# A change to a kernel

A Trainium2 kernel in raw Bass. Each change is traced through the code before it is run; then its result is given, and at the end why.

## The inputs

From the reference program:

~~~python
D_MODEL = 2048
BATCH = 1
SEQ = 256
DEPTH = 2
GRID_W = 64
N_MIXERS = 2
HEAD_DIM = 128
A_HEADS = 16
A_KV_HEADS = 4
ROPE_THETA = 10000.0
A_Q_BLOCK = 128
A_QKV_WIDTH = (A_HEADS + 2 * A_KV_HEADS) * HEAD_DIM
B_GROUPS = ((128, 1), (512, 4), (2048, 16))
B_HEADS_PER_GROUP = 8
B_Q_BLOCK = 64
B_WIDTH = len(B_GROUPS) * B_HEADS_PER_GROUP * HEAD_DIM
B_QKV_WIDTH = 3 * B_WIDTH
REL_BUCKETS = 32
REL_MAX_DISTANCE = 1024
D_FF = 5632
CONV_WIDTH = 3
EPS = 1e-6
NEG_INF = -1e30
N_A_LAYERS = (DEPTH + 1) // 2
N_B_LAYERS = DEPTH // 2
N_MIXERS_2 = 4
GROUP_WIDTH = D_MODEL // N_MIXERS_2
MIX_WIDTH = N_MIXERS_2 * GROUP_WIDTH
N_HEADS = GROUP_WIDTH // HEAD_DIM
Q_BLOCK = 128
RMS_EPS = 1e-6
NEG_INF_2 = -1e30
CMP_LEN = 32
CMP_STRIDE = 16
CMP_HIDDEN = HEAD_DIM
SEL_LEN = 64
SEL_TOPN = 16
WINDOW = 512
FORCED_BONUS = 1e6
MLA_Q_RANK = 384
MLA_KV_RANK = 128
MLA_NOPE = 128
MLA_ROPE = 64
MLA_V = 128
IN_WIDTH = sum(width for _, width in IN_SPLITS)
_drawn_inputs = setup_inputs
def setup_inputs(seed=0):
    out = dict(first_inputs(seed))
    for name, value in second_inputs(seed + 1).items():
        if name != "x":
            out[name + "_2"] = value
    return out
def setup_inputs(seed=0):
    import zlib
    import numpy as np
    out = dict(_drawn_inputs(seed))
    spreads = {}
    factors = {'a_q_gain': 8.0,
     'a_k_gain': 8.0,
     'mix_norm': 6.259,
     'conv_b': 3.063,
     'post_norm_g_2': 2.674,
     'nsa_cmp_pos_k_2': 55.004,
     'nsa_cmp_pos_v_2': 7.559,
     'mla_q_norm_g_2': 8.0,
     'mla_kv_norm_g_2': 8.0}
    for name, (base, spread) in spreads.items():
        noise = np.random.default_rng([zlib.crc32(name.encode()), seed]).standard_normal(out[name].shape)
        drawn = base * np.exp(spread * noise) if base else spread * noise
        out[name] = jnp.asarray(drawn.astype(out[name].dtype))
    for name, factor in factors.items():
        out[name] = (out[name] * factor).astype(out[name].dtype)
    return out
~~~

## The kernel

This version passes the check below. Parts that the changes do not touch are left out, as marked.

~~~python
from contextlib import ExitStack
import concourse.bass as bass
import numpy as np
from concourse import mybir
F32 = mybir.dt.float32
F32R = mybir.dt.float32r
ALU = mybir.AluOpType
ACT = mybir.ActivationFunctionType
AX_X = mybir.AxisListType.X
P = 128
TB = 2
S = TB * P
# ... lines 13 to 109 left out
def make_core(nc, w, ctx):
# ... lines 111 to 118 left out
    c.psum = ctx.enter_context(nc.psum_tensor("bank", [P, 8, 512], F32))
    c.bank = [c.psum[:, i, :] for i in range(8)]
# ... lines 121 to 128 left out
    c.spare = nc.alloc_sbuf_tensor_at("spare", [P, 2 * KT * S], F32, offset=nc.sbuf_base - 8 * KT * S)
# ... lines 130 to 187 left out
def three(pe, out, lh, ll, rh, rl, start, stop, skip=False):
    pe.matmul(out, lh, rh, start=start, stop=False, skip_group_check=skip)
    pe.matmul(out, lh, rl, start=False, stop=False, skip_group_check=skip)
    return pe.matmul(out, ll, rh, start=False, stop=stop, skip_group_check=skip)
def wide_high(c, pe, u, banks, k0):
    pe.wait_ge(c.w_high, u + 1)
    wh = split_view(c, u)[0]
    for i in range(2):
        for k in range(8):
            pe.matmul(banks[:, i, :], wh[:, k, i * P:(i + 1) * P], c.h[:, k0 + k, :, :].rearrange("p a n -> p (a n)"),
                      start=k0 + k == 0, stop=False, skip_group_check=True)
def wide_low(c, pe, u, banks, k0):
    pe.wait_ge(c.w_low, u + 1)
    wl = split_view(c, u)[1]
    for i in range(2):
        for k in range(8):
            ins = pe.matmul(banks[:, i, 0:S], wl[:, k, i * P:(i + 1) * P], c.hh[:, k0 + k, :],
                            start=False, stop=k0 + k == KT - 1, skip_group_check=True)
# ... lines 206 to 213 left out
def stage(c, keep=False):
    st = ExitStack()
    c.stages += 1
    tag = f"st{c.stages}_"
    def sb(name, shape, dt=F32):
        return st.enter_context(c.nc.sbuf_tensor(tag + name, shape, dt))
    before, c.sems = c.sems, ExitStack()
# ... lines 221 to 240 left out
class Boundary:
# ... lines 242 to 312 left out
    def idle_products(self, pe, n):
        c = self.c
        pe.wait_ge(c.o_squared, 8 * self.leaves() + 4)
        for _ in range(n):
            pe.matmul(self.bank(1, 0), c.hh[:, 0, 0:P], c.h[:, 1, :, :].rearrange("p a n -> p (a n)"), start=True, stop=True,
                      skip_group_check=True)
# ... lines 319 to 414 left out
        after, ahead = self.sums(dve, 0), self.sums(dve, 1)
# ... lines 416 to 445 left out
    def enter_pe(self, pe, s):
        if self.kind == "post":
            if s == 0:
                self.idle_products(pe, 13)
# ... lines 450 to 527 left out
class Tables:
    STEPS = 6
    def __init__(self, c, consts, scratch, sem):
        self.c, self.consts, self.scratch = c, consts, scratch
        self.small_rows = c.spare[0:68, 0:2 * P].rearrange("k (i p) -> k i p", i=2)
        self.conv_rows = c.spare[0:2 * FFC, 256:256 + 8 * P].rearrange("k (i a p) -> k i a p", i=2, a=4)
        self.table = c.spare[0:33, 1280:1280 + B_GROUPS * B_HEADS]
        self.hot = c.spare[0:33, 1536:1536 + B_GROUPS * 2 * S].rearrange("r (g n) -> r g n", g=B_GROUPS)
        self.bias_rows = c.spare[0:2 * CHUNKS, 4608:4608 + P]
        self.rows = c.spare[0:B_HEADS, 3072:3072 + B_GROUPS * 2 * S].rearrange("h (g n) -> h g n", g=B_GROUPS)
# ... lines 538 to 568 left out
        c, bank = self.c, self.c.bank[7]
# ... lines 570 to 589 left out
        c, bank = self.c, self.c.bank[7]
# ... lines 591 to 622 left out
        self.before, self.scalar, self.vector, self.jobs = None, {}, {}, {}
def qkv_product(c, consts, n_groups, per_group, take, loads, make_side):
# ... lines 625 to 628 left out
    with st:
# ... lines 630 to 632 left out
        first_in, first_high, first_low, eps_set = (sem(x) for x in ("first_in", "first_high", "first_low", "eps_set"))
# ... lines 634 to 636 left out
        side = make_side(sb, sem, taken, bound)
        own, turned, cleared = (sem(x) for x in ("own", "turned", "cleared"))
        jobs = [(g, job) for g in range(n_groups) for job in side.jobs.get(g, ())]
        first_late = n_groups - (1 if side.lag < per_group else 2)
        assert all(len(side.jobs.get(g, ())) <= 4 for g in range(first_late))
        left = {}
        block = st.enter_context(c.nc.Block())
        def group_before(j):
            g, rest = divmod(j - side.lag, per_group)
            return g - 1 if rest == 0 else -1
        def take_group(dve, g):
            dve.wait_ge(c.w_used, u0 + (g + 1) * per_group)
            bound.await_root(dve)
            for t in range(TB):
                take(dve, g, c.bank[4 + 2 * (g % 2) + t], t, bound).then_inc(taken, 1)
        @block.sync
        def _(sp):
            x = c.w["x"][0].rearrange("(t p) d -> p t d", p=P)
            def load_group(g):
                sp.dma_start(c.x[:, :, g * 512:(g + 1) * 512], x[:, :, g * 512:(g + 1) * 512]).then_inc(c.x_loaded[g], 16)
            sp.dma_start(c.ident[:, :], consts["ident"]).then_inc(g_loaded, 16)
            sp.dma_start(gain_rows[:, :], c.w["mix_norm"].rearrange("l (k p) -> (l k) p", p=P)).then_inc(g_loaded, 16)
            load_group(0)
            for i in range(2):
                sp.dma_start(first_raw[:, 2 * i:2 * i + 2, :], c.units[0][:, 2 * i:2 * i + 2, :]).then_inc(
                    c.arrived[0] if i else first_in, 16)
            for g in range(1, 4):
                load_group(g)
                load_unit(c, sp, g)
            load_unit(c, sp, 4)
            preload(c, sp, loads)
            for j in range(n):
                load_unit(c, sp, u0 + j + RAW)
        @block.scalar
        def _(act):
            def side_work(g):
                if g in side.scalar:
                    side.scalar[g](act)
            def take_jobs(group):
                for i, (g, job) in enumerate(jobs):
                    if g == group:
                        act.wait_ge(turned, i + 1)
                        take_job(act, job, c.bank[i % 4]).then_inc(cleared, 1)
            for name, at in (("ffn_norm", GAIN_FFN), ("pre_norm_g_2", GAIN_PRE)):
                act.dma_start(late_rows[at - GAIN_FFN:at - GAIN_FFN + 2 * KT, :],
                              c.w[name].rearrange("l (k p) -> (l k) p", p=P)).then_inc(late_loaded, 16)
            act.dma_start(late_rows[GAIN_END - GAIN_FFN:GAIN_END - GAIN_FFN + KT, :],
                          c.w["final_norm"].rearrange("(k p) -> k p", p=P)).then_inc(late_loaded, 16)
            act.wait_ge(eps_set, 1)
            act.activation(c.stat[:, 5, 0:1], c.eps[:, 0:1], ACT.Copy)
            act.wait_ge(g_taken, 1)
            for i in range(2):
                bound.high(act, 0, i)
                act.wait_ge(c.arrived[0] if i else first_in, 16)
                act.activation(c.high[0][:, halves[i]], c.raw[0][:, halves[i]], ACT.Copy).then_inc(c.w_high if i else first_high, 1)
            bound.high(act, 1)
            split_high(c, act, u0 + 1)
            bound.high(act, 2)
            for j in range(n):
                if j < n - 1:
                    split_high(c, act, u0 + j + AHEAD)
                if j == 0:
                    bound.high(act, 3)
                if j in (1, 2):
                    bound.square(act, 2 * j - 2)
                    bound.square(act, 2 * j - 1)
                if j == 3:
                    bound.root(act)
                if j % per_group == 0:
                    side_work(j // per_group - 1)
                take_jobs(group_before(j))
            side_work(n_groups - 1)
            for g in range(first_late, n_groups):
                take_jobs(g)
        @block.vector
        def _(dve):
            chain = Chain(dve, own)
            def side_work(g, i):
                if g in side.vector and 0 <= i < len(side.vector[g]):
                    if i == 0:
# ... lines 717 to 722 stand in the diff
            dve.wait_ge(g_taken, 1)
            for i in range(2):
                bound.low(dve, 0, i)
                dve.wait_ge(c.w_high if i else first_high, 1)
                dve.tensor_tensor(c.low[0][:, halves[i]], c.raw[0][:, halves[i]], c.high[0][:, halves[i]].bitcast(F32),
                                  ALU.subtract).then_inc(c.w_low if i else first_low, 1)
            bound.low(dve, 1)
            split_low(c, dve, u0 + 1)
            bound.low(dve, 2)
            for j in range(n):
                if j == 1:
                    bound.low(dve, 3)
                if j == 3:
                    dve.wait_ge(late_turned, 1)
                    dve.tensor_copy(c.gain[:, GAIN_FFN:], c.bank[2][:, 0:5 * KT]).then_inc(late_taken, 1)
                    dve.wait_ge(late_taken, 1)
                    first = c.gain[:, GAIN_PRE:GAIN_PRE + KT]
                    dve.tensor_tensor(first, first, c.gain[:, GAIN_END:GAIN_END + KT], ALU.mult)
                if j < n - 1:
                    split_low(c, dve, u0 + j + AHEAD)
                if j == 2:
                    bound.stats(dve)
                    side.before(chain)
                side_work(j // per_group - 1, j % per_group - side.wait)
                if j % per_group == per_group - 1:
                    take_group(dve, j // per_group)
            for i in range(len(side.vector.get(n_groups - 1, ()))):
                side_work(n_groups - 1, i)
            left[n_groups - 1] = chain.n
        @block.tensor
        def _(pe):
            def transposes(group):
                for i, (g, job) in enumerate(jobs):
                    if g == group:
                        pe.wait_ge(taken, 2 * (g + 1))
                        if left[g]:
                            pe.wait_ge(own, left[g])
# ... lines 760 to 768 stand in the diff
                for k in range(2):
                    kt = 4 * (u - u0) + k0 + k
                    for t in range(TB):
                        ins = three(pe, c.bank[4 + t][:, :], c.hh[:, kt, t * P:(t + 1) * P], c.hl[:, kt, t * P:(t + 1) * P],
                                    wh[:, k0 + k, :], wl[:, k0 + k, :], kt == 0, False)
                return ins
            pe.wait_ge(first_low, 1)
            first_products(u0, 0)
            pe.wait_ge(g_taken, 1)
            bound.turn(pe, 2)
            pe.wait_ge(c.w_low, 1)
            first_products(u0, 2).then_inc(c.w_used, 1)
            pe.wait_ge(c.w_low, 2)
            bound.await_chunks(pe, 4)
            first_products(u0 + 1, 0)
            bound.turn(pe, 3)
            first_products(u0 + 1, 2).then_inc(c.w_used, 1)
            for g in range(n_groups):
                if g >= 2:
                    pe.wait_ge(taken, 2 * (g - 1))
                if g == 1:
                    pe.wait_ge(late_taken, 1)
                for q in range(0 if g else 2, per_group):
                    u = u0 + g * per_group + q
                    if g == 0 and q == 3:
                        pe.wait_ge(late_loaded, 48)
                        pe.transpose(c.bank[2][:, 0:5 * KT], late_rows[:, :], c.ident[0:5 * KT, 0:5 * KT]).then_inc(late_turned, 1)
                    transposes(group_before(g * per_group + q))
                    pe.wait_ge(c.w_low, u + 1)
                    if g == 0:
                        bound.await_chunks(pe, 4 * q)
                    wh, wl = split_view(c, u)
                    for t in range(TB):
                        out = c.bank[4 + 2 * (g % 2) + t][:, :]
                        for k in range(4):
                            kt = 4 * q + k
                            ins = three(pe, out, c.hh[:, kt, t * P:(t + 1) * P], c.hl[:, kt, t * P:(t + 1) * P],
                                        wh[:, k, :], wl[:, k, :], kt == 0, kt == KT - 1)
                    ins.then_inc(c.w_used, 1)
            for g in range(first_late, n_groups):
                transposes(g)
    c.u0 += n
def out_product(c, per_group, bound=None):
    st, sb, sem = stage(c)
    u0 = c.u0
    n = 4 * per_group
    if bound:
        bound.unit = [u0 + (g + 1) * per_group - 1 for g in range(4)]
    with st:
        block = st.enter_context(c.nc.Block())
        def group_before(j, lag):
            g, rest = divmod(j - lag, per_group)
            return g - 1 if rest == 0 and g >= 1 else None
        @block.sync
        def _(sp):
            load_steps(c, sp, n)
        @block.scalar
        def _(act):
            split_high(c, act, u0 + 1)
            for j in range(n):
                if bound and group_before(j, 1) is not None:
                    bound.high(act, group_before(j, 1))
                if bound and group_before(j, 2) is not None:
                    bound.square(act, group_before(j, 2))
                if j < n - 1:
                    split_high(c, act, u0 + j + AHEAD)
        @block.vector
        def _(dve):
            def take(g):
                dve.wait_ge(c.w_used, u0 + (g + 1) * per_group)
                for t in range(TB):
                    cols = c.x[:, t, g * 512:(g + 1) * 512]
                    dve.tensor_tensor(cols, c.bank[SUM_BANK[g] + t], cols, ALU.add)
            split_low(c, dve, u0 + 1)
            for j in range(n):
                g = group_before(j, 0)
                if g is not None:
                    if bound:
                        bound.take(dve, g)
                    else:
# ... lines 849 to 856 left out
        def _(pe):
# ... lines 858 to 873 left out
def ffn(c, layer, enter, leave, scratch=None):
    st, sb, sem = stage(c)
    with st:
# ... lines 877 to 897 left out
        u0, _, slabs, _ = parts[-1]
# ... lines 899 to 901 left out
        def _(sp):
            for u0, s0, slabs, _ in parts:
# ... lines 904 to 906 left out
        def _(act):
# ... lines 908 to 960 left out
        def _(dve):
# ... lines 962 to 1029 left out
        def _(pe):
# ... lines 1031 to 1067 left out
def turn_stage(c, jobs):
    st, sb, sem = stage(c)
    with st:
# ... lines 1071 to 1073 left out
        def _(pe):
# ... lines 1075 to 1079 left out
        def _(act):
# ... lines 1081 to 1085 left out
def attention(c, units, joint=False, make_tables=None):
# ... lines 1087 to 1091 left out
    with st:
# ... lines 1093 to 1104 left out
        if tables:
            @block.sync
            def _(sp):
# ... lines 1108 to 1116 left out
        def _(pe):
# ... lines 1118 to 1165 left out
        def _(dve):
# ... lines 1167 to 1240 left out
        def _(act):
# ... lines 1242 to 1364 left out
class MixerB:
# ... lines 1366 to 1374 left out
    def run(self, enter, leave):
# ... lines 1376 to 1378 left out
        st, _, sem = stage(c)
        with st:
# ... lines 1381 to 1388 left out
            def _(sp):
                self.sync(sp)
            @block.scalar
            def _(act):
                self.scalar(act)
            @block.vector
            def _(dve):
                self.vector(dve)
            @block.tensor
            def _(pe):
# ... lines 1399 to 1615 left out
        bank, slot = 4 + 2 * (m % 2), self.slot(m)
# ... lines 1617 to 1684 left out
        before = self.out_step(s - 1)
# ... lines 1686 to 1711 left out
class Hybrid:
# ... lines 1713 to 1825 left out
    def run(self, ends, out):
# ... lines 1827 to 1830 left out
        st, _, sem = stage(c, keep=True)
# ... lines 1832 to 1837 left out
        with st:
# ... lines 1839 to 1846 left out
            def _(sp):
# ... lines 1848 to 1856 left out
            def _(act):
# ... lines 1858 to 1862 left out
            def _(dve):
# ... lines 1864 to 1870 left out
            def _(pe):
# ... lines 1872 to 1992 left out
    def pe_heads(self, pe, s):
# ... lines 1994 to 2010 left out
        for it in self.heads:
            b = it.n % 2
            if it.value_at == s:
# ... lines 2014 to 2019 left out
                if it.kind == "cmp":
                    ins = pe.matmul(half, it.value(0), self.prob_t[0:N_CMP, b, 0:S], start=it.first, stop=it.last,
                                    skip_group_check=True)
                else:
                    pe.matmul(half, it.value(0), self.prob_t[:, b, 0:S], start=it.first, stop=False,
                              skip_group_check=True)
                    ins = pe.matmul(half[:, P:S], it.value(1), self.prob_t[:, b, 2 * P:3 * P], start=False,
                                    stop=it.last, skip_group_check=True)
# ... lines 2028 to 2056 left out
    def pe_jobs(self, pe, s):
        c, bank = self.c, self.c.bank[3]
# ... lines 2059 to 2125 left out
        if s == F0 + 10:
            begin(17)
            pe.wait_ge(self.rotated, 5)
            pe.matmul(bank[0:H2, 0:S], self.f[:, 2, 1, :], self.strict[:, P:3 * P], start=True, stop=False,
                      skip_group_check=True)
            pe.matmul(bank[0:H2, 0:P], self.f[:, 2, 0, :], self.strict[:, 0:P], start=False, stop=True,
                      skip_group_check=True).then_inc(self.jobs, 1)
# ... lines 2133 to 2154 left out
        bank = 4 + 2 * (n % 2)
# ... lines 2156 to 2172 left out
        c, bank = self.c, self.c.bank[3]
# ... lines 2174 to 2303 left out
        bank = 4 + 2 * (n % 2)
# ... lines 2305 to 2400 left out
        c, bank = self.c, self.c.bank[3]
# ... lines 2402 to 2471 left out
def scoped(c, outer, tag):
    def sb(name, shape, dt=F32):
        return outer.enter_context(c.nc.sbuf_tensor(f"{tag}_{name}", shape, dt))
# ... lines 2475 to 2570 left out
~~~

## The check

Each version is built for the chip and then run in the instruction-level simulator with its race detector on. The run must end, and the outputs must be finite and agree with the reference within bounds. A version can fail by a data race, a semaphore race, a deadlock, NaN or inf, wrong values, a read of memory that it has not written, or a refusal by the build. The simulator fills memory that was never written with NaN and refuses most reads of bytes that still belong to an earlier tile.

## Change 1, to the kernel above

~~~diff
--- before.py
+++ after.py
@@ -717,6 +717,7 @@
                         dve.wait_ge(taken, 2 * (g + 1))
                     side.vector[g][i](chain)
                 left[g] = chain.n
+            dve.memset(c.h[:, 12, :, :].bitcast(F32).rearrange("p a n -> p (a n)"), 0.0)
             dve.memset(c.eps[:, :], EPS).then_inc(eps_set, 1)
             dve.wait_ge(g_turned, 1)
             dve.tensor_copy(c.gain[:, 0:2 * KT], c.bank[6][:, 0:2 * KT]).then_inc(g_taken, 1)
@@ -760,9 +761,17 @@
                         if i >= 4:
                             pe.wait_ge(cleared, i - 3)
                         transpose_job(c, pe, job, c.bank[i % 4]).then_inc(turned, 1)
+            def idle_products(n):
+                for _ in range(n):
+                    pe.matmul(c.bank[7][:, :], c.h[:, 12, 0, 0:P], c.h[:, 12, :, :].rearrange("p a n -> p (a n)"), start=True, stop=True,
+                              skip_group_check=True)
+            pe.wait_ge(eps_set, 1)
+            idle_products(4)
             pe.wait_ge(g_loaded, 32)
             pe.transpose(c.bank[6][:, 0:2 * KT], gain_rows[:, :], c.ident[0:2 * KT, 0:2 * KT]).then_inc(g_turned, 1)
+            idle_products(6)
             bound.turn(pe, 0)
+            idle_products(9)
             bound.turn(pe, 1)
             def first_products(u, k0):
                 wh, wl = split_view(c, u)
~~~

### Trace

1. The diff, in order.
 - Hunk 1, DVE: a memset of 0.0 over `c.h[:, 12, :, :]`, viewed as F32 and flattened, before `dve.memset(c.eps[:, :], EPS).then_inc(eps_set, 1)`.
 - Hunk 2a, PE: `idle_products(n)`, a 512-column product of `c.h` slice 12 with itself into `c.bank[7]`.
 - Hunk 2b, PE: `wait_ge(eps_set, 1)` and 4 products before the `g_loaded` wait.
 - Hunk 2c, PE: 6 products after the gain transpose and 9 between `turn(pe, 0)` and `turn(pe, 1)`.

2. Shapes. `wide_high` streams `c.h[:, k0 + k, :, :].rearrange("p a n -> p (a n)")` into `banks[:, i, :]`, 512 columns wide. So a=2, n=S=256, and slice 12 holds 512 elements per partition. The memset covers all 512. The stationary `c.h[:, 12, 0, 0:P]` is 128 by 128. The output is 512 fp32, 2048 bytes, exactly one bank, which the Trainium skill's PSUM page gives as the limit. Both operands come from one tensor, so their dtypes agree. The form matches `Boundary.idle_products`.

3. Is slice 12 written before PE reads it? The memset carries no increment; the next DVE instruction carries `eps_set`. The skill's PSUM page calls the VectorE queue strict FIFO, and the VectorE page says that the next operation does not start until the pipe empties, but warns that this is no visibility fence for an immediate same-engine read. Here the reader is on PE, behind the semaphore of a whole later memset. The 512-element write is drained before that memset starts, and the increment comes at the latter's completion. The reader is thus not the immediately following operation that the warning measures. This closes on `then_inc(eps_set, 1)` plus the pipe flush.

4. Can the eps wait block? DVE reaches both memsets without any printed wait ahead of them in its stream. `eps_set` goes 0 to 1, and ACT also waits for 1; a second waiter consumes nothing. PE then waits for `g_loaded` 32, fed by two SP DMAs that wait on nothing here. DVE's `g_turned` wait follows the memsets, so there is no cycle.

5. Does zeroing slice 12 damage real activations? Chunk 3 covers kt 12 to 15. PE issues `bound.turn(pe, 3)` only after `first_products(u0 + 1, 0)`, and those products read kt 4 and 5. `first_products(u0, ...)` reads kt 0 to 3. The real slice 12 is first needed at q=3, behind `bound.await_chunks(pe, 12)`. The real writers are `bound.high(act, 3)` at j=0 and `bound.low(dve, 3)` at j=1, both after the memset.

6. Could `bound.high(act, 3)` overwrite slice 12 while an idle product still reads it? Its input is chunk 3's transposed data, which PE makes after all 19 idle products. MATMULs start and complete in program order by the TensorE page. A semaphore on turn 3 therefore covers the idle reads and, through `eps_set`, the memset. The wait inside `high` is left out, but the data cannot be taken from PSUM without it.

7. Bank 7 by hand. The gain transpose uses bank 6. `first_products` uses banks 4 and 5. Group 0 ends in 4 and 5; group 1 uses 6 and 7 and starts with kt==0, so `first_mm` clears the bank's bits and overwrites what the bank holds. Group 3 likewise restarts bank 7. Jobs use banks 0 to 3. Late gains use bank 2. The six products after the gain transpose run while DVE reads bank 6, a different bank, which the skill's collision rule permits.

8. Does `bound.turn(pe, 0)` use bank 7, with ACT reading it under the nine products? The bank map of `Boundary` is left out. Chunk 0 turned into bank 6 would meet the unread gains there, since PE has no `g_taken` wait before turn 0. One chunk is 4 × 256 fp32, two banks. The `late_taken` wait before group 1 protects bank 2, used by jobs. All of this points to banks 0 to 3, but the deciding line is not printed.

9. Operand rules. `bitcast(F32)` on the memset while the matmul probably reads F32R: zero is exact either way. Whether the builder demands an F32R-writing producer is not stated by the Trainium skill. The same `.bitcast(F32)` form appears on `c.high[0]` only as a read, so this does not settle it.

10. Do any DMAs or aliases touch slice 12? `c.spare` spans 2·KT·S fp32, the size of `c.h`, and may alias it. `Tables` uses it in attention, and this stage names it nowhere in printed lines. The block loads `x`, gains and units only. No existing buffer grows.

11. Weighing: no printed line gives a fault. The riskiest new access is the idle read of slice 12, closed by `pe.wait_ge(eps_set, 1)` ahead and by turn 3's place behind. The residual risks are the unseen turn banks and the producer dtype check. The forecast is a pass.

Verdict before the run: it passes the check (chance of passing: 77 in 100).

### Result

The version passed the check.

## Why change 1 passed

A near version read memory that it had not written, or went out of bounds:

~~~text
RuntimeError: Attempt to read data for sbuf tensor h (id: 20) accessed memory that's potentially conflicting with
  - spare_54 (line 129, 
~~~

From that version to this one:

~~~diff
--- before.py
+++ after.py
@@ -718,5 +718,5 @@
                     side.vector[g][i](chain)
                 left[g] = chain.n
-            dve.memset(c.spare[:, 0:512], 0.0)
+            dve.memset(c.h[:, 12, :, :].bitcast(F32).rearrange("p a n -> p (a n)"), 0.0)
             dve.memset(c.eps[:, :], EPS).then_inc(eps_set, 1)
             dve.wait_ge(g_turned, 1)
@@ -764,5 +764,5 @@
             def idle_products(n):
                 for _ in range(n):
-                    pe.matmul(c.bank[7][:, :], c.h[:, 0, 0, 0:P], c.h[:, 0, :, :].rearrange("p a n -> p (a n)"), start=True, stop=True,
+                    pe.matmul(c.bank[7][:, :], c.h[:, 12, 0, 0:P], c.h[:, 12, :, :].rearrange("p a n -> p (a n)"), start=True, stop=True,
                               skip_group_check=True)
             pe.wait_ge(eps_set, 1)
~~~

The easiest place to break was the source of the idle products. They run before `Boundary` has filled `c.h`, so slice 12 must be written first, under the name `h`. The memset of `c.h[:, 12, :, :]` does that, and `pe.wait_ge(eps_set, 1)` puts the read behind the next DVE instruction.

The near version zeroed `c.spare[:, 0:512]` and read `c.h[:, 0, ...]`. `c.spare` is a separate tensor laid at `nc.sbuf_base - 8 * KT * S`. The message names both `h` and `spare_54`: a write through the overlay does not count as `h`'s data. The deciding rule, that most reads of bytes belonging to another tensor are refused, comes from the check and the message.

Slice 12 likely avoids a second hazard as well. Nine products follow `bound.turn(pe, 0)`, when `bound.high(act, 0, i)` may write chunk 0. With slice 0 they could race (not run apart). Chunk 3 is turned only by `bound.turn(pe, 3)`, after all 19 products on PE.

Bank 7 keeps no harm for group 1: it is the first printed product group in it, and its first product has `kt == 0` as start, so the idle result is not added to.

On a chip. No chip run of this version is shown, and a pass in the simulator leaves that open.

The trace in hindsight. The forecast was right; steps 3, 5 and 6 decided it.

Step 3 is false where it says the write "is drained before that memset starts". The Vector page lets an instruction that is not held start earlier, and by its model two SBUF outputs starting in the same quadrant do not hold. The pass settles the order only for the simulator.

Step 8 guesses: "All of this points to banks 0 to 3". The printed `pe.wait_ge(g_taken, 1)` before `bound.turn(pe, 2)` suggests, without proving, that a later turn uses bank 6. Steps 6 and 8 rest on the left-out `Boundary` lines. Step 10 left the alias at "may"; the message confirms it. Its sentence "The block loads `x`, gains and units only" is false: the printed block also loads `c.ident` and calls `preload(c, sp, loads)`, whose targets are not printed.

The result settles, for this check, the doubts over turn banks and the bitcast producer.

To carry over. When filler matmuls are added before their operand exists, check that the bytes are zeroed through the same tensor name the matmul reads, not through an overlay, and that the slice's real writer cannot start until the last filler product is done.
